# A change to a kernel

A Trainium2 kernel in raw Bass. Each change is traced through the code before it is run; then its result is given, and at the end why.

## The inputs

From the reference program:

~~~python
D_MODEL = 1024
BATCH = 1
SEQ = 256
DEPTH = 1
GRID_W = 64
CTX_LEN = 256
N_MIXERS = 4
N_MOD = 6
EPS = 1e-6
FFN_HIDDEN = -(-8 * D_MODEL // (3 * 256)) * 256
GLA_HEADS = 4
GLA_QK = D_MODEL // 2
GLA_VD = D_MODEL
GLA_DK = GLA_QK // GLA_HEADS
GLA_DV = GLA_VD // GLA_HEADS
GLA_RANK = 16
GLA_GATE_NORM = 16.0
GLA_CHUNK = 64
GLA_IN = 2 * GLA_QK + GLA_VD + D_MODEL + 2 * GLA_RANK
HY_SHORT = 3
HY_BANDS = 16
HY_EMB = 1 + 2 * HY_BANDS
HY_FILTER_DIM = 64
HY_DECAY_TARGET = 1e-2
HY_FAST_DECAY = 0.3
HY_SLOW_DECAY = 1.5
ML_HEADS = 4
ML_INNER = 2 * D_MODEL
ML_DH = ML_INNER // ML_HEADS
ML_BLOCK = 4
ML_NBLOCKS = ML_INNER // ML_BLOCK
ML_CONV = 3
ML_CHUNK = 64
S5_GROUP = 16
S5_GROUPS = D_MODEL // S5_GROUP
S5_STATE = 64
S5_DT_MIN = 1e-3
S5_DT_MAX = 1e-1
N_GLA = (DEPTH + 3) // N_MIXERS
N_HY = (DEPTH + 2) // N_MIXERS
N_ML = (DEPTH + 1) // N_MIXERS
N_S5 = DEPTH // N_MIXERS
CHUNK = 64
A_HEADS = 8
A_DK = 128
A_DV = 128
A_CONV = 4
A_W = A_HEADS * A_DV
B_HEADS = 16
def setup_inputs(seed=0):
    out = dict(first_inputs(seed))
    for name, value in second_inputs(seed + 1).items():
        if name != "x":
            out[name + "_2"] = value
    return out
def setup_inputs(seed=0):
    import zlib
    import numpy as np
    out = dict(_drawn_inputs(seed))
    spreads = {}
    factors = {'gla_norm_g': 5.529,
     'b_ada_2': 3.086,
     'b_gate_2': 8.0,
     'a_log_2': 5.908,
     'norm_a_2': 8.0,
     'rel_bias_2': 5.005,
     'ln1_b_2': 2.781,
     'b_conv_ffn_2': 7.932,
     'ln2_b_2': 2.849}
    for name, (base, spread) in spreads.items():
        noise = np.random.default_rng([zlib.crc32(name.encode()), seed]).standard_normal(out[name].shape)
        drawn = base * np.exp(spread * noise) if base else spread * noise
        out[name] = jnp.asarray(drawn.astype(out[name].dtype))
    for name, factor in factors.items():
        out[name] = (out[name] * factor).astype(out[name].dtype)
    return out
~~~

## The kernel

This version passes the check below. Parts that the changes do not touch are left out, as marked.

~~~python
from contextlib import ExitStack
import concourse.bass as bass
from concourse import mybir
import numpy as np
F32 = mybir.dt.float32
F32R = mybir.dt.float32r
I32 = mybir.dt.int32
ALU = mybir.AluOpType
ACT = mybir.ActivationFunctionType
AX_X = mybir.AxisListType.X
P = 128
D = 1024
KT = D // P
T = 256
# ... lines 15 to 19 left out
GH, GDK, GDV = 4, 128, 256
DH, DDK = 8, 128
BH, BDH = 16, 64
REL = 320
# ... lines 24 to 26 left out
RAW, PARTS, TURNS = 6, 4, 4
LAYERS = [("mod_first", "R", 8), ("gla_k", "S", 2), ("gla_q", "S", 2), ("gla_r", "S", 4),
# ... lines 29 to 35 left out
def plan_stream():
    laid, first, stream, count_of = [], {}, [], {"S": 0, "R": 0, "A": 0}
    turn = 0
    for layer, pattern, count in LAYERS:
        first[layer] = (count_of["S"], turn)
        for n in range(count):
            for kind in pattern:
                if kind == "R":
                    laid.append((kind, n // 2 + 4 * (n % 2)))
                else:
                    laid.append((kind, LAID[layer] + n if kind == "S" and layer in LAID else count_of[kind]))
                stream.append((kind, count_of[kind]))
                count_of[kind] += 1
# ... lines 49 to 56 stand in the diff
           ("ln2_g_2", 8), ("ln2_b_2", 8), ("conv_ffn_2", 132), ("b_conv_ffn_2", 44)]
COL, NCOL = {}, 0
for _name, _n in COLUMNS:
    COL[_name] = NCOL
    NCOL += _n
CONSTANTS, GLA_CONSTANTS, ALL_CONSTANTS = 10, 16, 56
# ... lines 63 to 66 left out
ADDED = [p for p, name in enumerate(SOLVE) if name in ("T2", "T4", "T8", "W")]
# ... lines 68 to 74 left out
for _i in range(8):
    FILL.update({("pair", _i): 70 + 4 * _i, ("rest", _i): 72 + 4 * _i})
FILL.update({("a", 1): 104, ("a", 2): 108, ("a", 3): 112, "ended": 112})
def tended(step):
# ... lines 79 to 87 left out
    return FILL[order[order.index(step) - 1]]
def two_blocks(nc, panels, x, ctx_x, columns, c_rows, w_glr, w_gate, w_beta_a, head_rows, rel_bias, out):
    _, first, stream, halves = plan_stream()
    row_of = {entry: n for n, entry in enumerate(stream)}
    place = {entry: u for u, entry in enumerate(halves)}
    with ExitStack() as ctx:
        def sb(name, shape, dt=F32, scope=ctx):
            return scope.enter_context(nc.sbuf_tensor(name, shape, dt))
        signals = {}
        def S(name):
            if name not in signals:
                signals[name] = ctx.enter_context(nc.semaphore(name))
            return signals[name]
        PB = ctx.enter_context(nc.psum_tensor("panel_banks", [P, TURNS, 512], F32))
        MB = ctx.enter_context(nc.psum_tensor("work_banks", [P, 4, 512], F32))
# ... lines 103 to 105 left out
        xt = sb("x_t", [P, KT, T])
# ... lines 107 to 111 left out
        modc = sb("mod_cols", [P, 48, 2])
        mod2 = sb("mod2_cols", [P, 48])
        sc_a = sb("scale_a", [P, 2, 8])
        gcol = sb("gate_cols", [P, 8])
        rs = sb("rs", [P, 512])
        eps = sb("eps", [P, 4])
        m16t, m16, d32, d64, ident64 = (rs[:, n * 64:n * 64 + 64] for n in range(5))
        dec = sb("g_decay", [P, 8, 4])
        ends = sb("g_ends", [P, 8])
        above = rs[:, T:T + P]
        below = rs[:, T + P:T + 2 * P]
        mod_flat = modc[:].rearrange("p a b -> p (a b)")
# ... lines 124 to 129 left out
        with ExitStack() as scope:
            hhi = sb("act_hi", [P, 16, T], F32R, scope)
            hlo = sb("act_lo", [P, 16, T], F32R, scope)
# ... lines 133 to 136 left out
        def arena(name, size, scope):
            tensor, at = sb(name, [P, size], F32, scope), [0]
            def take(*shape, at_=None):
                n = int(np.prod(shape))
                start = at[0] if at_ is None else at_
                if at_ is None:
                    at[0] += n
# ... lines 144 to 150 left out
            take.at = at
            return take
        WORK = 25600
        with ExitStack() as scope:
# ... lines 155 to 160 left out
            g_a = take(GH, 4, T, at_=take.at[0] - 4096)
            e_at = take.at[0]
# ... lines 163 to 168 left out
            s_at = take.at[0]
# ... lines 170 to 175 left out
            xc = take(KT, T, at_=e_at + 2048)
            sq1 = take(KT, 2 * T, at_=e_at + 4096)
            mod_rows = take(8, 256, at_=GH * T)
            cpad = take(KT, 32, at_=0)
            group_sum = ends[:, 0:2]
            h1 = take(KT, 2 * T, at_=s_at)
# ... lines 182 to 197 left out
        with ExitStack() as scope:
            take = arena("mix_work", WORK, scope)
            m_at = take.at[0]
# ... lines 201 to 210 left out
            t_at = take.at[0]
# ... lines 212 to 225 left out
            bv = take(2, D, at_=m_at + 2048)
            bx = take(BH, T, at_=m_at + 8192)
            bp = take(4, 384, at_=m_at + 12288)
            bpt = take(4, 384, at_=m_at)
            bst = take(4, 8, at_=m_at + 13824)
            ga = take(16, T, at_=m_at + 14336)
# ... lines 232 to 237 stand in the diff
        def _(sp):
            for u, (loaded, n, part) in enumerate(halves):
                if u >= RAW:
                    kind, i, h = halves[u - RAW]
                    if kind != "R":
                        sp.wait_ge(S(RELEASE[kind]), 2 * i + h + 1)
# ... lines 244 to 246 left out
                sp.dma_start(raw[:, u % RAW], panels[row_of[loaded, n]][:, part * HALF:part * HALF + HALF])\
# ... lines 248 to 253 left out
        def _(pool):
# ... lines 255 to 267 left out
            step(pool.memset(cpad, 0.0))
# ... lines 269 to 280 left out
                            keep(v, ALU.is_ge, -(size // 2), [[-size, 64 // size], [0, size]], 1)
                            keep(v, ALU.is_ge, size // 2 - 1, [[0, 64 // size], [-1, size]], 0)
            step(pool.memset(twice_diag[:], 1.0))
            keep(twice_diag[:], ALU.not_equal, 0, [[-1, P]], 1, 2.0)
            step(pool.memset(eps[:, 0:1], EPS_RMS))
            step(pool.memset(eps[:, 1:2], EPS_LN))
# ... lines 287 to 301 stand in the diff
            step(pool.memset(above, 1.0))
            keep(above, ALU.is_ge, -1, [[-1, P]], 1)
            step(pool.memset(below, 1.0))
            keep(below, ALU.is_ge, -1, [[1, P]], -1)
            assert made[0] == GLA_CONSTANTS, made[0]
# ... lines 307 to 313 left out
            for n, b in enumerate((0, 2)):
# ... lines 315 to 321 left out
        def _(pe):
            split = [0]
            turn = [0]
            def parts_of(j, k):
                s = (2 * j + k // 4) % PARTS
                return whi[:, s], wlo[:, s]
            def open_half(j, h):
                pe.wait_ge(S("parts_ready"), 2 * j + h + 1)
            def take_turn():
                t = turn[0]
                turn[0] += 1
                if t >= TURNS:
                    pe.wait_ge(S("panel_evacuated"), t - TURNS + 1)
                return t % TURNS
            def three_pass(out_, weights, moving, start, stop):
                (a_hi, a_lo), (b_hi, b_lo) = weights, moving
                for p, (a, b) in enumerate(((a_hi, b_hi), (a_hi, b_lo), (a_lo, b_hi))):
                    ins = pe.matmul(out_, a, b, start=start and p == 0, stop=stop and p == 2,
                                    skip_group_check=True)
                return ins
            def quarter(j, h, m, b, x_unit, nf=1, ready=None):
                o = PB[:, b[m], :] if nf == 2 else PB[:, b[0], m * T:m * T + T]
                for k in range(4 * h, 4 * h + 4):
                    w0 = k % 4 * 256 + m * P
                    if ready and m == 0:
                        pe.wait_ge(S(ready), k + 1)
                    ins = three_pass(o, tuple(w[:, w0:w0 + P] for w in parts_of(j, k)),
                                     tuple(v[:, x_unit(k):x_unit(k) + nf, :] for v in (hhi, hlo)),
                                     start=(k == 0 and (nf == 2 or m == 0)), stop=(k == KT - 1))
                if m:
                    ins.then_inc(S("multiplied"), 1)
            def panel(j, x_unit, nf=1, ready=None):
                b = [take_turn() for _ in range(nf)]
                for h in range(2):
                    open_half(j, h)
                    for m in range(2):
                        quarter(j, h, m, b, x_unit, nf, ready)
            def token_quarter(j, h, n, b, x_unit, tile):
                unit, t0 = tile
                for k in range(4 * h, 4 * h + 4):
                    ins = three_pass(PB[:, b, (n % 2) * 256:(n % 2) * 256 + 256],
                                     tuple(v[:, x_unit(k) + unit, t0:t0 + P] for v in (hhi, hlo)),
                                     tuple(w[:, k % 4 * 256:k % 4 * 256 + 256] for w in parts_of(j, k)),
                                     start=(k == 0 and n % 2 == 0), stop=(k == KT - 1))
                return ins
            def token_panel(j, x_unit, tiles):
                b = [take_turn() for _ in range(len(tiles) // 2)]
                for h in range(2):
                    open_half(j, h)
                    for n, tile in enumerate(tiles):
# ... lines 372 to 391 stand in the diff
            pe.wait_ge(S("c_ready"), 1)
            row_product(0)
            def input_sum(n, signal):
                pe.wait_ge(S("squares_folded"), n + 1)
                pe.matmul(MB[:, 0, n * T:n * T + T], ones[:, 0:P], sq1[:, 0, n * T:n * T + T], start=True, stop=True)\
                    .then_inc(S(signal), 1)
            input_sum(0, "x_sum")
            row_product(1)
            turn_rows(0)
            input_sum(1, "norm_sum")
            row_product(2)
            row_product(3)
# ... lines 404 to 423 stand in the diff
            for k in range(KT):
                for g in range(4):
                    ins = pe.matmul(MB[32 * g:32 * g + 32, 0, 0:P], wgl[:, k, :], h1[:, k, g * P:g * P + P],
                                    start=(k == 0), stop=(k == KT - 1))
                    if k == KT - 1:
# ... lines 429 to 441 left out
            for h in range(2):
                open_half(j, h)
                for m in range(2):
                    quarter(j, h, m, b, pair, 2)
# ... lines 446 to 449 left out
            for _ in range(6):
                panel(j, pair)
# ... lines 452 to 461 left out
            def lat_scores():
                pe.wait_ge(S("lat_keys"), 1)
                for h in range(GH):
                    pe.wait_ge(S("ctx_weights"), h + 1)
                    for n, (key, query) in enumerate(((g_k1[:, h, 0:P], g_q1[:, h, 0:P]), (g_k2[:, 0, h, :], g_q2[:, 0, h, :]),
# ... lines 467 to 486 left out
            def gla_norm(h):
                pe.wait_ge(S("gla_squares"), h + 1)
                for v in range(2):
                    ins = pe.matmul(PB[:, h // 2, (h % 2) * T:(h % 2) * T + T], ones[:, 0:P], g_sq[:, h, v, :],
# ... lines 491 to 493 left out
            for i in range(4):
                token_panel(j, pair, [(0, 0), (0, P), (1, 0), (1, P)])
# ... lines 496 to 513 left out
            def idle_products(n):
                for _ in range(n):
                    pe.matmul(MB[:, 3, 0:T], hhi[:, 8, 0:P], hhi[:, 9, :], start=True, stop=True)
            def norm_part(name, count, r, src, bank=0, signal="norm_sum", tiles=1):
                pe.wait_ge(S(name), count + r + 1)
                for k in range(2 * r, 2 * r + tiles):
                    ins = pe.matmul(MB[:, bank, 0:T], ones[:, 0:P], src[:, k, :], start=(k == 0),
# ... lines 521 to 535 left out
            for r in range(4):
                if r == 0:
                    pe.wait_ge(S("norm_factor"), 2)
# ... lines 539 to 543 left out
            def project_hidden(j, first_turn, name):
                turn[0] = first_turn
                banks = {}
                def part(f, m):
# ... lines 548 to 559 left out
                for i in range(11):
                    f = 2 * i
                    if i == 0:
                        tile(0, range(6))
                        tile(1, range(6))
                        for n in range(2):
                            tile(n, (6, 7)).then_inc(S("multiplied"), 1)
                    elif i < 10:
                        for n in range(2):
                            tile(f + n, range(KT)).then_inc(S("multiplied"), 1)
                    else:
# ... lines 571 to 573 left out
                        for m in range(KT):
                            for n in range(2):
                                ins = part(f + n, m)
                                if m == KT - 1:
                                    ins.then_inc(S("multiplied"), 1)
# ... lines 579 to 583 left out
            pe.wait_ge(S("norm_factor"), 3)
# ... lines 585 to 587 left out
            for i in range(12):
# ... lines 589 to 600 left out
                pe.wait_ge(S("norm_factor"), 4)
# ... lines 602 to 614 left out
            def fill(step):
                while filled[0] < FILL.get(step, 0):
# ... lines 617 to 625 left out
                    else:
                        ins = token_quarter(j + q // 4, q // 2 % 2, q % 2, held[0], single, (0, q % 2 * P))
                        if q % 2:
                            ins.then_inc(S("multiplied"), 1)
# ... lines 630 to 650 left out
            def solve_step(t, p):
# ... lines 652 to 658 left out
                elif p - 1 in ADDED:
                    pe.wait_ge(S(f"added{t}"), ADDED.index(p - 1) + 1)
# ... lines 661 to 757 left out
            def band_out(i):
# ... lines 759 to 763 left out
                for n in range(2):
                    for m, r in enumerate(HALVES):
                        o = PB[r, out_bank[0], i % 2 * T:i % 2 * T + T]
# ... lines 767 to 775 left out
            for i in range(8):
# ... lines 777 to 779 left out
                fill(("pair", i))
# ... lines 781 to 810 left out
        def _(act):
# ... lines 812 to 814 left out
            act.dma_start(xt[:], x).then_inc(S("x_landed"), 16)
            act.dma_start(xc, ctx_x).then_inc(S("ctx_landed"), 16)
# ... lines 817 to 823 left out
            def upper_half(v):
                while done[0] <= min(v, 2 * N_SPLIT - 1):
                    v_, (j, h) = done[0], divmod(done[0], 2)
                    u = place["S", j, h]
                    act.wait_ge(S(f"landed{u % RAW}"), 16 * (u // RAW + 1))
                    if v_ >= PARTS:
                        act.wait_ge(S("multiplied"), v_ - PARTS + 1)
                    act.activation(whi[:, v_ % PARTS, :], raw[:, u % RAW, :], ACT.Copy)\
                        .then_inc(S("upper_ready"), 1)
                    done[0] += 1
            def upper_parts(j):
                upper_half(2 * j + 1)
            def product(j):
                upper_half(2 * j + 4)
                act.wait_ge(S("multiplied"), 2 * j + 2)
            def factor(out_, sums, n, which, name):
                then(act.activation(out_, sums, ACT.Ln, scale=1.0 / n, bias=eps[:, which:which + 1]))
                act.activation(out_, out_, ACT.Exp, scale=-0.5).then_inc(S(name), 1)
# ... lines 842 to 844 left out
            act.wait_ge(S("columns_landed"), 16)
            act.wait_ge(S("constants"), 1)
            act.activation(cpad.rearrange("p k c -> p c k")[:, 0:2, :], cols[:, 0:16].rearrange("p (a b) -> p a b", a=2), ACT.Silu)\
                .then_inc(S("c_ready"), 1)
            exp_table()
# ... lines 850 to 866 stand in the diff
            act.wait_ge(S("x_landed"), 16)
            act.activation(sq1[:, 4:8, 0:T], xt[:, 4:8], ACT.Square).then_inc(S("input_squares"), 1)
            act.wait_ge(S("constants"), CONSTANTS)
            act.wait_ge(S("x_sum"), 1)
            factor(rs[:, 0:T], MB[:, 0, 0:T], D, 0, "x_factor")
            act.wait_ge(S("ctx_landed"), 16)
            act.activation(sq1[:, 0:4, T:2 * T], xc[:, 0:4], ACT.Square).then_inc(S("input_squares"), 1)
            read_rows(1)
# ... lines 875 to 890 stand in the diff
            act.dma_start(w_ba[:], w_beta_a).then_inc(S("small_landed"), 16)
            act.dma_start(hrow, head_rows).then_inc(S("small_landed"), 16)
            upper_parts(1)
            turn = 0
            def bank():
                nonlocal turn
                turn += 1
                return PB[:, (turn - 1) % TURNS, :]
            def pair(b):
                return b.rearrange("p (a b) -> p a b", a=2)
            def evacuate_keys(i):
                for m in range(2):
                    act.activation(g_k[:, 2 * i + m, :], bank(), ACT.Copy).then_inc(S("panel_evacuated"), 1)
# ... lines 904 to 906 left out
            def soft(d):
# ... lines 908 to 910 left out
                then(act.activation(e4, e4, ACT.Exp, scale=-1.0))
                upper_half(6 + d)
                act.activation(e4, e4, ACT.Ln, bias=eps[:, 2:3]).then_inc(S("gate_soft"), 1)
            def decays(d):
                act.wait_ge(S("cumulated"), d + 1)
                q4, k4, dec4 = g_q1[:, 4 * d:4 * d + 4, :], g_k1[:, 4 * d:4 * d + 4, :], dec[:, 4 * d:4 * d + 4, :]
                act.activation(k4, q4, ACT.Exp, scale=-1 / 16).then_inc(S("gate_exp"), 1)
                act.activation(dec4, dec4, ACT.Exp, scale=1 / 16)
                act.activation(q4, q4, ACT.Exp, scale=1 / 16)
                for i in range(4 * d, 4 * d + 4):
                    ins = act.activation(g_k3[:, i, :], g_x[:, i, T:2 * T], ACT.Exp, scale=-1 / 16, bias=ends[:, i:i + 1])
                ins.then_inc(S("gate_exp"), 1)
            def evacuate_queries(i):
                act.wait_ge(S("multiplied"), 2 * j + 2)
                act.activation(g_q[:, 2 * i:2 * i + 2, :], pair(bank()), ACT.Copy).then_inc(S("panel_evacuated"), 1)
            soft(0)
            soft(1)
            upper_half(8)
            product(1)
            evacuate_keys(1)
            upper_half(9)
            j = 2
            evacuate_queries(0)
            upper_half(10)
            decays(0)
            upper_half(11)
            j = 3
            evacuate_queries(1)
            upper_half(14)
            decays(1)
            upper_half(15)
            j = 4
            for i in range(4):
                product(j)
                act.activation(g_r[:, 2 * i:2 * i + 2, :], pair(bank()), ACT.Silu).then_inc(S("panel_evacuated"), 1)
# ... lines 946 to 953 left out
            def gla_factor(n):
                act.wait_ge(S("gla_norm_sum"), n + 1)
                factor(g_rs[:, 2 * n:2 * n + 2, :].rearrange("p a b -> p (a b)"), PB[:, n, :], GDV, 0, "gla_factor")
            for i in range(4):
                if i < 2:
                    product(j)
                act.wait_ge(S("multiplied"), 2 * j + 2)
                for m in range(2):
                    act.activation(g_v[:, 2 * m:2 * m + 2, i * GDV:i * GDV + GDV], pair(bank()), ACT.Copy)\
# ... lines 963 to 966 left out
                for h in range(GH):
                    if i == 0:
                        act.wait_ge(S("ctx_scores"), h + 1)
                        act.activation(g_a[:, h, 2:4, :], pair(MB[:, h, :]), ACT.Copy).then_inc(S("ctx_weights"), 1)
                    elif i == 1:
                        act.wait_ge(S("lat_scores"), h + 1)
                        act.activation(g_a[:, h, 0:2, :], pair(MB[:, h, :]), ACT.Copy).then_inc(S("lat_weights"), 1)
# ... lines 974 to 979 left out
            def upper_tiles(name, src, done_name, base=0, ready=0, bias=None):
                for k in range(KT):
                    act.wait_ge(S(name), ready + k + 1)
                    if bias is None:
                        ins = act.activation(hhi[:, base + k, :], src(k), ACT.Copy)
                    else:
                        ins = act.activation(hhi[:, base + k, :], src(k), ACT.Identity, bias=bias(k))
                    ins.then_inc(S(done_name), 1)
            for k in range(KT):
# ... lines 989 to 992 left out
                act.activation(hhi[:, k, :], g_o[:, k // 2, k % 2, :], ACT.Copy).then_inc(S("gla_hi"), 1)
            upper_parts(13)
            def evacuate_scaled(b, r, scale):
                act.activation(sq2[:, 2 * r:2 * r + 2, :], pair(b), ACT.Square).then_inc(S("squares"), 1)
# ... lines 997 to 1001 left out
            for i in range(4):
                if i < 2:
                    product(j)
                act.wait_ge(S("multiplied"), 2 * j + 2)
# ... lines 1006 to 1022 left out
            def hidden_upper(i, name):
                act.wait_ge(S(name), i + 1)
                act.activation(fhi[:, i, :], f_g[:, i % 2, :], ACT.Copy).then_inc(S("panel_evacuated"), 1)
# ... lines 1026 to 1041 left out
            def hidden_out(count, r):
                if r < 3:
                    act.wait_ge(S("hidden_out"), 3 * count + r + 1)
                else:
                    act.wait_ge(S("multiplied"), 2 * j)
            act.wait_ge(S("gains_ready"), 2)
            for r in range(4):
                hidden_out(0, r)
                b = bank()
                act.activation(sq2[:, 2 * r:2 * r + 2, :], pair(b), ACT.Square).then_inc(S("squares"), 1)
# ... lines 1052 to 1058 left out
            for r in range(4):
# ... lines 1060 to 1063 left out
                for k in (2 * r, 2 * r + 1):
                    act.wait_ge(S("h3_ready"), k + 1)
                    act.activation(hhi[:, k, :], h3[:, k, :], ACT.Copy).then_inc(S("h3_hi"), 1)
            upper_parts(j + 1)
            def delta_rows():
                act.wait_ge(S("beta_a_sum"), 2)
                act.activation(hb[:, 1, :], MB[0:DH, 0, 0:T], ACT.Exp, scale=-1.0)
                act.activation(hm[:, 4, :], MB[32:40, 0, 0:T], ACT.Abs, bias=hrow[:, 1:2]).then_inc(S("rows_act"), 1)
# ... lines 1072 to 1075 left out
            for i in range(12):
                product(j)
                b = bank()
                for m in range(2):
                    ins = act.activation(cy[:, i % 2, m, :], b[:, m * T:m * T + T], ACT.Identity,
                                         scale=col("conv_a_2", 72 + 2 * i + m))
# ... lines 1082 to 1104 left out
            def tend(step):
                while 2 * taken[0] + 2 <= tended(step):
# ... lines 1107 to 1109 left out
                    if g % 2:
                        act.wait_ge(S("multiplied"), 2 * j + g + 1)
# ... lines 1112 to 1126 left out
            act.activation(rs2, all_banks, ACT.Ln, bias=eps[:, 0:1]).then_inc(S("sums_read"), 1)
            act.wait_ge(S("sums_read"), 1)
            act.activation(rs2, rs2, ACT.Exp, scale=-0.5).then_inc(S("qk_factor"), 1)
            tend("k_sums")
            act.wait_ge(S("qk_sums"), 2)
            act.activation(rsq, all_banks, ACT.Ln, bias=eps[:, 0:1]).then_inc(S("sums_read"), 1)
# ... lines 1133 to 1136 left out
            act.activation(rsq, rsq, ACT.Exp, scale=-0.5).then_inc(S("qk_factor"), 1)
# ... lines 1138 to 1140 left out
            for p in range(len(SOLVE)):
                for t in range(2):
                    dst = {"A": s_a, "N2": s_w, "N2T": s_n, "N4": s_nt, "N4T": s_w, "N8": s_n, "T": s_nt, "U": s_w}\
                        .get(SOLVE[p])
                    if dst:
                        act.wait_ge(S(f"solve_product{t}"), 2 * p + 2 if p < 15 else p + 16)
                        r = slice(0, P) if p < 15 else slice(64 * (p - 15), 64 * (p - 15) + 64)
                        act.activation(flat(dst[t][r]), MB[r, 2 * t + p % 2, :], ACT.Copy).then_inc(S(f"copied{t}"), 1)
# ... lines 1149 to 1158 left out
            for c, name in enumerate(("begun", "corrected")):
                act.wait_ge(S("corrected"), c + 1)
                act.activation(vn[c], flat(MB[:, 0:2, :]), ACT.Copy).then_inc(S("v_new"), 1)
                if c:
                    act.wait_ge(S("band_masked"), 1)
                    src = bass.AP(rel_bias.tensor, 0, [[1, 64], [REL, BH], [1, T]])
                    act.dma_start(bx[64:128, :, :], src).then_inc(S("bias_landed"), 16)
                    src = bass.AP(rel_bias.tensor, 0, [[1, 64], [REL, BH], [1, T - 64]])
                    act.dma_start(bx[0:64, :, 64:T], src).then_inc(S("bias_landed"), 16)
# ... lines 1168 to 1170 left out
            for b in range(4):
                act.wait_ge(S("delta_out"), b + 1)
                act.activation(odq[:, 2 * b:2 * b + 2, :], pair(MB[:, b, :]), ACT.Square).then_inc(S("delta_squares"), 1)
# ... lines 1174 to 1188 left out
            for i in range(8):
# ... lines 1190 to 1192 left out
                act.activation(bpt[:, 2 * (i % 2):2 * (i % 2) + 2, :], MB[:, 2:4, 0:384], ACT.Copy).then_inc(S("probs_turned"), 1)
# ... lines 1194 to 1196 left out
                if i == 6:
                    act.wait_ge(S("band_scores"), BH)
                    act.wait_ge(S("delta_gated"), 2)
                    act.activation(flat(hhi[:, 8:16, :]), flat(od), ACT.Copy).then_inc(S("oa_hi"), 1)
                if i % 2:
                    act.wait_ge(S("band_out"), 2 * i + 2)
                    act.activation(ob[:, i - 1:i + 1, :], pair(bank()), ACT.Copy).then_inc(S("panel_evacuated"), 1)
                if i == 7:
                    act.wait_ge(S("multiplied"), 2 * j + 48)
                    act.wait_ge(S("panel_evacuated"), first["branch_a"][1])
                    act.activation(flat(hhi[:, 0:8, :]), flat(ob), ACT.Copy).then_inc(S("ob_hi"), 1)
# ... lines 1208 to 1219 left out
            for i in range(4):
                product(j)
                act.activation(yb[:, 2 * i:2 * i + 2, :], pair(bank()), ACT.Copy).then_inc(S("panel_evacuated"), 1)
# ... lines 1223 to 1230 left out
            for i in range(4):
                product(j)
                b = bank()
                for m in range(2):
                    f = 2 * i + m
                    ins = act.activation(y3[:, f, :], b[:, m * T:m * T + T], ACT.Identity,
                                         scale=mod2[:, 16 + f:17 + f])
# ... lines 1238 to 1240 left out
            def layer_norm(count):
                act.wait_ge(S("ln_sum"), count)
                act.activation(rs[:, 0:T], MB[:, 0, 0:T], ACT.Copy, scale=1.0 / D).then_inc(S("ln_mean"), 1)
# ... lines 1244 to 1250 left out
            upper_tiles("ln_scaled", lambda k: h2[:, k, :], "h4_hi", bias=lambda k: sc_a[:, 0, k:k + 1])
            for i in range(22):
                product(j)
                b = bank()
                for m in range(2):
                    ins = act.activation(f_u[:, i % 2, m, :], b[:, m * T:m * T + T], ACT.Identity,
                                         scale=col("conv_ffn_2", 88 + 22 * m + i),
                                         bias=col("b_conv_ffn_2", 22 * m + i))
# ... lines 1259 to 1262 left out
                if 6 <= i < 6 + KT:
                    act.wait_ge(S("ln_scaled"), KT + i - 5)
                    act.activation(xt[:, i - 6, :], y3[:, i - 6, :], ACT.Identity, bias=col("ln1_b_2", i - 6))\
# ... lines 1266 to 1275 left out
            for r in range(4):
                hidden_out(1, r)
                b = bank()
                for m in range(2):
                    f = 2 * r + m
                    ins = act.activation(y3[:, f, :], b[:, m * T:m * T + T], ACT.Identity,
                                         scale=mod2[:, 40 + f:41 + f])
                ins.then_inc(S("panel_evacuated"), 1)
            layer_norm(2)
            for k in range(KT):
                act.wait_ge(S("ln_scaled"), 2 * KT + k + 1)
                act.activation(f_out[:, k, :], y3[:, k, :], ACT.Identity, bias=col("ln2_b_2", k)).then_inc(S("out_ready"), 1)
        @block.vector
        def _(dve):
# ... lines 1290 to 1295 left out
            def lower_half(v):
                while done[0] <= min(v, 2 * N_SPLIT - 1):
                    v_, (j, h) = done[0], divmod(done[0], 2)
                    u = place["S", j, h]
                    dve.wait_ge(S("upper_ready"), v_ + 1)
                    dve.tensor_tensor(wlo[:, v_ % PARTS, :], raw[:, u % RAW, :],
                                      whi[:, v_ % PARTS, :].bitcast(F32), ALU.subtract)\
                        .then_inc(S("parts_ready"), 1)
                    done[0] += 1
            def lower_parts(j):
                lower_half(2 * j + 1)
# ... lines 1307 to 1315 left out
            def accumulate_half():
# ... lines 1317 to 1321 left out
                dst = modc[:, 16 + f, 0:1] if f < 32 else mod2[:, f - 32:f - 31]
                dve.wait_ge(S(f"landed{u % RAW}"), 16 * (u // RAW + 1))
                dve.tensor_tensor_reduce(raw[:, u % RAW, :], raw[:, u % RAW, :], cwide[:], 1.0, 0.0,
                                         ALU.mult, ALU.add, dst).then_inc(S("accumulated"), 1)
# ... lines 1326 to 1329 left out
            then(dve.tensor_tensor(group_sum, ident[:, 0:2], ident[:, 32:34], ALU.add))
            then(dve.tensor_tensor(group_sum, group_sum, ident[:, 64:66], ALU.add))
            then(dve.tensor_tensor(group_sum, group_sum, ident[:, 96:98], ALU.add))
            dve.wait_ge(S("columns_landed"), 16)
            dve.wait_ge(S("x_landed"), 16)
            def fold_input(n, src, mine):
                part = slice(n * T, n * T + T)
                then(dve.tensor_tensor(sq1[:, mine, part], src[:, mine], src[:, mine], ALU.mult))
                dve.wait_ge(S("input_squares"), n + 1)
                then(dve.tensor_tensor(sq1[:, 0:4, part], sq1[:, 0:4, part], sq1[:, 4:8, part], ALU.add))
                then(dve.tensor_tensor(sq1[:, 0:2, part], sq1[:, 0:2, part], sq1[:, 2:4, part], ALU.add))
                dve.tensor_tensor(sq1[:, 0, part], sq1[:, 0, part], sq1[:, 1, part], ALU.add).then_inc(S("squares_folded"), 1)
            fold_input(0, xt[:], slice(0, 4))
            dve.wait_ge(S("ctx_landed"), 16)
            fold_input(1, xc, slice(4, 8))
            def h1_scale(q):
                f = 2 * q
# ... lines 1347 to 1375 stand in the diff
            dve.tensor_copy(glr, MB[:, 0, 0:P]).then_inc(S("glr_ready"), 1)
            lower_half(4)
            def gate_bias(d):
                dve.wait_ge(S("gate_sum"), 4 * d + 4)
                for i in range(4):
                    dve.tensor_scalar(g_x[:, 4 * d + i, :].rearrange("p (a b) -> p a b", a=4), MB[:, :, i * P:i * P + P],
                                      col("gla_b_gate", 4 * d + i), None, ALU.add).then_inc(S("gate_biased"), 1)
            gate_bias(0)
            lower_half(5)
            gate_bias(1)
            lower_half(6)
            dve.wait_ge(S("constants"), GLA_CONSTANTS)
            def cumulate(d):
# ... lines 1389 to 1391 left out
                if d:
                    lower_half(9)
                x4 = x4 if d == 0 else x4[:, ::-1]
                for n in range(2):
                    v = slice(n * D, n * D + D)
                    ins = dve.tensor_tensor_scan(x4[:, v], resets[:, v], x4[:, v], 0.0, ALU.mult, ALU.add)
                    if n == 0:
                        lower_half(7 + 3 * d)
                then(ins)
                lower_half(8 + 3 * d)
# ... lines 1402 to 1419 left out
            lower_half(12)
            dve.wait_ge(S("panel_evacuated"), 4)
            decay_keys(0)
            lower_half(14)
            then(decay_keys(1))
            lower_half(15)
# ... lines 1426 to 1430 left out
            lower_half(16)
# ... lines 1432 to 1465 left out
            then(dve.tensor_tensor(modc[:, 16:40, 0], modc[:, 16:40, 0], col("mod_b", 16, 24), ALU.add))
            dve.tensor_tensor(gcol[:], modc[:, 16:24, 0], col("norm_g", 8, 8), ALU.mult)\
                .then_inc(S("gains_ready"), 1)
            def lower_tile(k, src, name, base=0, bias=None):
                dve.wait_ge(S(name + "_hi"), k + 1)
                hi, lo = hhi[:, base + k, :].bitcast(F32), hlo[:, base + k, :]
                if bias is None:
# ... lines 1473 to 1495 left out
            def fold(wait_for, count, name):
                dve.wait_ge(S(wait_for), count)
                r = (count - 1) % 4
                dve.tensor_tensor(sq2[:, 2 * r, :], sq2[:, 2 * r, :], sq2[:, 2 * r + 1, :], ALU.add).then_inc(S(name), 1)
# ... lines 1500 to 1506 left out
            def add_normed(r):
                dve.wait_ge(S("dve_step"), steps[0])
                dve.tensor_tensor(group(xt, r), group(xt, r), group(y1, r), ALU.add).then_inc(S("x_new"), 1)
            def normed(count, r):
                if r == 0:
                    dve.wait_ge(S("norm_factor"), count)
# ... lines 1513 to 1523 left out
            dve.wait_ge(S("norm_factor"), 3)
# ... lines 1525 to 1625 left out
            for b, ti, tj, row, op in ((0, 0, 0, 0, ALU.subtract), (2, 1, 1, 0, ALU.subtract), (1, 1, 0, 2, ALU.add)):
                dve.tensor_tensor(dm[:, :, b * P:b * P + P], eg[:, :, ti * P:ti * P + P],
                                  over_tokens(gl_tok[:, row, tj, :], P), op).then_inc(S("decay_diff"), 1)
# ... lines 1629 to 1752 left out
            def merge(i):
                dve.wait_ge(S("panel_evacuated"), first["branch_b"][1] + i + 1)
                then(dve.tensor_tensor(group(yb, i), group(yb, i), ga[:, 8 + 2 * i:10 + 2 * i, :], ALU.mult))
                dve.tensor_tensor(group(ya, i), group(ya, i), group(yb, i), ALU.add).then_inc(S("merged"), 1)
            def residual(turn, r):
                dve.wait_ge(S("panel_evacuated"), turn + r + 1)
                then(dve.scalar_tensor_tensor(group(y3, r), group(xt, r), ALPHA, group(y3, r), ALU.mult, ALU.add))
                dve.tensor_tensor(sq2[:, 2 * r, :], y3[:, 2 * r, :], y3[:, 2 * r + 1, :], ALU.add).then_inc(S("ln_in"), 1)
# ... lines 1761 to 1901 left out
~~~

## The check

Each version is built for the chip and then run in the instruction-level simulator with its race detector on. The run must end, and the outputs must be finite and agree with the reference within bounds. A version can fail by a data race, a semaphore race, a deadlock, NaN or inf, wrong values, a read of memory that it has not written, or a refusal by the build. The simulator fills memory that was never written with NaN and refuses most reads of bytes that still belong to an earlier tile.

## Change 1, to the kernel above

~~~diff
--- before.py
+++ after.py
@@ -49,8 +49,9 @@
         turn += {"gla_k": 2 * count, "gla_v": 2 * count, "mod_first": 0, "mods": 0, "ffn_in": 22, "ffn_out": 4, "ffn_out_rest": 0, "down_rest": 0, "band_q": 2 * count,
                  "down": 4, "gates": count + BH // 4}.get(layer, count)
     halves = [(kind, i, h) for kind, i in stream for h in range(2)]
-    halves.remove(("S", 0, 0))
-    halves.insert(halves.index(("R", 6, 0)), ("S", 0, 0))
+    for part, row in ((0, 4), (1, 7)):
+        halves.remove(("S", 0, part))
+        halves.insert(halves.index(("R", row, 0)), ("S", 0, part))
     return laid, first, stream, halves
 COLUMNS = [("c", 8), ("c_ctx", 8), ("mod_b", 48), ("norm_g", 32), ("gla_b_gate", 8), ("gla_norm_g", 2),
            ("b_ada_2", 48), ("b_gate_2", 16), ("conv_a_2", 96), ("norm_a_2", 1), ("ln1_g_2", 8), ("ln1_b_2", 8),
@@ -232,6 +233,8 @@
             ya = take(KT, T, at_=m_at + 18432)
             yb = take(KT, T, at_=m_at + 20480)
             ob = take(KT, T, at_=m_at + 22528)
+        def row_bank(a):
+            return PB[:, a % TURNS] if a not in (4, 5) else MB[:, a - 2]
         rows_dram = nc.dram_tensor("delta_rows", (DH, 2 * T), F32)
         block = ctx.enter_context(nc.Block())
         @block.sync
@@ -287,15 +290,11 @@
             step(pool.memset(eps[:, 2:3], 1.0))
             step(pool.memset(wgp, 0.0))
             assert made[0] == CONSTANTS, made[0]
+            pool.wait_ge(S("mods_read"), 3)
             for g in range(4):
                 for d in range(2):
                     pool.dma_start(wgp[32 * g + 16 * d:32 * g + 16 * d + 16, 512 * d:512 * d + 512], w_gate[d])\
                         .then_inc(S("gate_w_landed"), 16)
-            for n, (name, src) in enumerate((("x_factor", xt[:]), ("norm_factor", xc))):
-                pool.wait_ge(S(name), 1)
-                for k in range(KT):
-                    pool.tensor_tensor(h1[:, k, n * T:n * T + T], src[:, k, :], rs[:, n * T:n * T + T], ALU.mult)\
-                        .then_inc(S("h1_scaled"), 1)
             pool.wait_ge(S("h1_lo"), KT)
             step(pool.memset(resets, 1.0))
             step(pool.memset(resets.rearrange("p (a b) -> p a b", b=T)[:, :, 0], 0.0))
@@ -372,20 +371,25 @@
                         ins = token_quarter(j, h, n, b[n // 2], x_unit, tile)
                     ins.then_inc(S("multiplied"), 1)
             def row_product(a):
-                if a >= TURNS:
+                if a > 5:
                     pe.wait_ge(S("rows_read"), a - TURNS + 1)
                 for h in range(2):
                     u = place["R", a, h]
                     pe.wait_ge(S(f"landed{u % RAW}"), 16 * (u // RAW + 1))
                     for g in range(4):
-                        pe.matmul(PB[32 * g:32 * g + 32, a % TURNS, 0:256], cpad[:, 4 * h + g, :],
+                        pe.matmul(row_bank(a)[32 * g:32 * g + 32, 0:256], cpad[:, 4 * h + g, :],
                                   raw[:, u % RAW, g * 256:g * 256 + 256], start=(h == 0), stop=(h == 1))\
                             .then_inc(S(f"rows{g}"), 1)
             def turn_rows(q):
+                if q:
+                    pe.wait_ge(S("norm_factor"), 1)
+                if q > 1:
+                    pe.wait_ge(S("mods_read"), q - 1)
                 for a in (2 * q, 2 * q + 1):
                     pe.wait_ge(S("rows_read"), a + 1)
                     for m in range(2):
-                        o = MB[:, (q + 1) % 4, 4 * (a % 2) + 2 * m:4 * (a % 2) + 2 * m + 2]
+                        at = 8 * q + 4 * (a % 2) + 2 * m
+                        o = MB[:, (q + 1) % 2, at:at + 2]
                         rows = slice(m * P, m * P + P)
                         ins = pe.matmul(o, mod_rows[:, a, rows], group_sum, start=True, stop=True)
                 ins.then_inc(S("rows_turned"), 1)
@@ -404,20 +408,29 @@
             turn_rows(1)
             row_product(4)
             row_product(5)
-            turn_rows(2)
-            row_product(6)
-            row_product(7)
             pair = lambda k: 2 * k
             j = 0
             b = [take_turn() for _ in range(2)]
-            open_half(j, 0)
-            quarter(j, 0, 0, b, pair, 2, "h1_lo")
-            pe.wait_ge(S("norm_factor"), 1)
+            def key_tile(k):
+                if k % 4 == 0:
+                    open_half(0, k // 4)
+                pe.wait_ge(S("h1_lo"), k + 1)
+                for m in range(2):
+                    w0 = k % 4 * 256 + m * P
+                    ins = three_pass(PB[:, b[m], :], tuple(w[:, w0:w0 + P] for w in parts_of(0, k)),
+                                     tuple(v[:, 2 * k:2 * k + 2, :] for v in (hhi, hlo)),
+                                     start=(k == 0), stop=(k == KT - 1))
+                if k % 4 == 3:
+                    ins.then_inc(S("multiplied"), 1)
+            key_tile(0)
+            row_product(6)
+            turn_rows(2)
+            key_tile(1)
+            row_product(7)
+            key_tile(2)
             turn_rows(3)
-            quarter(j, 0, 1, b, pair, 2)
-            open_half(j, 1)
-            for m in range(2):
-                quarter(j, 1, m, b, pair, 2, "h1_lo")
+            for k in range(3, KT):
+                key_tile(k)
             j += 1
             pe.wait_ge(S("small_landed"), 16)
             pe.wait_ge(S("mods_read"), 4)
@@ -850,17 +863,15 @@
             def read_rows(a):
                 for g in range(4):
                     act.wait_ge(S(f"rows{g}"), 2 * a + 2)
-                act.activation(mod_rows[:, a, :], PB[:, a % TURNS, 0:256], ACT.Copy).then_inc(S("rows_read"), 1)
+                act.activation(mod_rows[:, a, :], row_bank(a)[:, 0:256], ACT.Copy).then_inc(S("rows_read"), 1)
+            def h1_shift(q, s):
+                for k in (2 * q, 2 * q + 1):
+                    act.wait_ge(S("h1_scaled"), 2 * q + 2 * s + k + 1)
+                    o = h1[:, k, s * T:s * T + T]
+                    act.activation(o, o, ACT.Identity, bias=modc[:, k, s:s + 1]).then_inc(S("h1_ready"), 1)
             def h1_upper(q):
-                act.wait_ge(S("mods_read"), q + 1)
                 for k in (2 * q, 2 * q + 1):
-                    act.wait_ge(S("h1_scaled"), KT + k + 1)
-                    o = h1[:, k, T:2 * T]
-                    act.activation(o, o, ACT.Identity, scale=sc_a[:, 1, k:k + 1], bias=modc[:, k, 1:2])\
-                        .then_inc(S("h1_ready"), 1)
-                for k in (2 * q, 2 * q + 1):
-                    act.wait_ge(S("h1_ready"), k + 1)
-                    act.wait_ge(S("h1_x"), k + 1)
+                    act.wait_ge(S("h1_ready"), 2 * q + 3 + k)
                     act.activation(hhi[:, 2 * k:2 * k + 2, :].rearrange("p a b -> p (a b)"), h1[:, k, :], ACT.Copy)\
                         .then_inc(S("h1_hi"), 1)
             read_rows(0)
@@ -875,16 +886,24 @@
             act.wait_ge(S("norm_sum"), 1)
             factor(rs[:, T:2 * T], MB[:, 0, T:2 * T], D, 0, "norm_factor")
             read_rows(2)
+            h1_shift(0, 0)
             read_rows(3)
+            h1_shift(0, 1)
+            upper_half(0)
             h1_upper(0)
             read_rows(4)
+            h1_shift(1, 0)
+            h1_shift(1, 1)
             read_rows(5)
             h1_upper(1)
-            upper_half(0)
+            read_rows(6)
+            upper_half(1)
+            h1_shift(2, 0)
+            h1_shift(2, 1)
             h1_upper(2)
-            read_rows(6)
             read_rows(7)
-            upper_half(1)
+            h1_shift(3, 0)
+            h1_shift(3, 1)
             h1_upper(3)
             act.dma_start(cwide[:], bass.AP(c_rows.tensor, 0, [[0, P], [1, D]])).then_inc(S("c_landed"), 16)
             act.wait_ge(S("small_landed"), 16)
@@ -1347,29 +1366,30 @@
                 dve.wait_ge(S("rows_turned"), q + 1)
                 for n in range(2):
                     ins = dve.tensor_tensor(modc[:, 8 * n + f:8 * n + f + 2, :],
-                                            MB[:, (q + 1) % 4, 4 * n:4 * n + 4].rearrange("p (a b) -> p a b", b=2),
+                                            MB[:, (q + 1) % 2, 8 * q + 4 * n:8 * q + 4 * n + 4].rearrange("p (a b) -> p a b", b=2),
                                             over_tokens(col("mod_b", 8 * n + f, 2), 2), ALU.add)
                 then(ins)
                 dve.scalar_tensor_tensor(sc_a[:, :, f:f + 2], modc[:, 8 + f:10 + f, :].rearrange("p k s -> p s k"), 1.0,
                                          over_tiles(col("norm_g", f, 2), 2), ALU.add, ALU.mult).then_inc(S("mods_read"), 1)
                 dve.wait_ge(S("mods_read"), q + 1)
-                for k in (f, f + 1):
-                    dve.wait_ge(S("h1_scaled"), k + 1)
-                    o = h1[:, k, 0:T]
-                    dve.tensor_scalar(o, o, sc_a[:, 0, k:k + 1], modc[:, k, 0:1], ALU.mult, ALU.add).then_inc(S("h1_x"), 1)
+                for n, (name, src) in enumerate((("x_factor", xt[:]), ("norm_factor", xc))):
+                    dve.wait_ge(S(name), 1)
+                    for k in (f, f + 1):
+                        dve.scalar_tensor_tensor(h1[:, k, n * T:n * T + T], src[:, k, :], sc_a[:, n, k:k + 1],
+                                                 rs[:, n * T:n * T + T], ALU.mult, ALU.mult).then_inc(S("h1_scaled"), 1)
             def h1_lower(q):
                 for k in (2 * q, 2 * q + 1):
                     dve.wait_ge(S("h1_hi"), k + 1)
                     lower(flat(hlo[:, 2 * k:2 * k + 2, :]), h1[:, k, :], flat(hhi[:, 2 * k:2 * k + 2, :]), "h1_lo")
             h1_scale(0)
+            lower_half(0)
             h1_lower(0)
             h1_scale(1)
             h1_lower(1)
-            lower_half(0)
             h1_scale(2)
+            lower_half(1)
             h1_lower(2)
             h1_scale(3)
-            lower_half(1)
             h1_lower(3)
             lower_parts(1)
             dve.wait_ge(S("glr_sum"), 4)
~~~

### Trace

1. The hunks, in order.
- `plan_stream`: ("S",0,0) goes before ("R",4,0), ("S",0,1) before ("R",7,0); `place` and the `raw` slots shift.
- `row_bank`: rows 4, 5 go to `MB[:, 2]`, `MB[:, 3]`; the rest to `PB[:, a % 4]`.
- Pool: the `wgp` DMAs wait `mods_read` 3; the `h1` multiplies leave, with their `x_factor` and `norm_factor` waits.
- `row_product` waits `rows_read` only for a > 5. `turn_rows` writes `MB[:, (q + 1) % 2]` at 8q, with new waits.
- PE: `key_tile(k)` replaces `quarter` for j = 0, interleaved with rows 6, 7 and turns 2, 3.
- ACT: new `h1_shift`, shorter `h1_upper`, new order.
- DVE: `h1_scale` writes `h1` itself; `lower_half(0)` and `lower_half(1)` move earlier.

2. Slots, RAW = 6. The order is u0..7 = R0..R3, u8 = S00, u9,10 = R4, u11,12 = R5, u13,14 = R6, u15 = S01, u16,17 = R7, u18,19 = S10, S11. Slot u reuses u − 6. S00 needs (R,1,0) consumed, R6's halves need (R,3,1) and S00 released, S01 needs (R,4,0), R7 needs (R,4,1) and (R,5,0). The SP wait for kind "R" is left out (lines 244 to 246). S00 is released after ACT `upper_half(0)` and DVE `lower_half(0)`, both placed before anything that needs row 6.

3. Banks of the key tiles. Turns 0, 1 give b = [0, 1], with no `panel_evacuated` wait. `key_tile(0)` writes PB0 and PB1 after `h1_lo` 1. That follows `h1_hi` 1 from `h1_upper(0)`, which waits `h1_ready` 3, hence `h1_scaled` 3, hence `rows_turned` 1, which followed `rows_read` 2. Rows 0 and 1 were read. Rows 6, 7 use PB2, PB3 and wait `rows_read` 3 and 4, the reads of rows 2 and 3. The open group in PB0/PB1 sees no foreign `start=True`, because the interleaved products write PB2, PB3, MB1 and MB0.

4. MB2 and MB3. Does anything else hold them early? The old turns used `(q + 1) % 4` and have moved off. Rows 4, 5 are the first printed writers, so no wait is needed, and `read_rows(4)` waits `rows{g}` 10. The later gate products over all MB banks come after `turn_rows(2)`, which waited `rows_read` 6.

5. MB1 and MB0 under `turn_rows`. q = 0 writes MB1 columns 0..8, q = 1 MB0 8..16, q = 2 MB1 16..24, q = 3 MB0 24..32. The DVE reads `8 * q + 4 * n`, equal to `at` for a % 2 = n, m = 0. The Trainium skill, "PSUM — Partial Sum Buffer", has two engines colliding on one bank even at different columns, so each write needs the bank's last reader finished.
- q = 1: ACT reads MB0 in both `factor` calls. `norm_factor` 1 fires on the Exp that follows `then(Ln)`, and `x_factor`'s Ln ran earlier on the same FIFO queue. Closed by `pe.wait_ge(S("norm_factor"), 1)`.
- q = 2: the DVE's q = 0 reads of MB1 precede `then(ins)` and `mods_read` 1, which is waited.
- q = 3: `mods_read` 2 covers the q = 1 reads of MB0.
- `wgl` products into MB0: `mods_read` 4 covers the q = 3 reads.

6. Counts. The DVE increments `h1_scaled` in the order (n0,f), (n0,f+1), (n1,f), (n1,f+1), so tile (s,k) is number 4q + 2s + (k − 2q) + 1 = 2q + 2s + k + 1, as `h1_shift` waits. For q = 0: 1, 2, 3, 4; for q = 3, s = 1, k = 7: 16. `h1_ready` follows the same numbering; `2q + 3 + k` is the (s = 1, k) entry: 3, 4 for q = 0, 15, 16 for q = 3. Each semaphore has one incrementing engine now. `modc` bias reads are covered through `h1_scaled`, which follows `mods_read` q + 1. `multiplied` still gains one at k = 3 and one at k = 7. `parts_of(0, k)` and `w0` match `quarter`.

7. Does the interleave deadlock? PE in sequence: `turn_rows(1)` needs `rows_read` 4; ACT does `h1_shift(0,0)` first, needing `h1_scaled` 2, which needs `rows_turned` 1 and `x_factor`. `key_tile(0)` needs `parts_ready` 1 and `h1_lo` 1: ACT `upper_half(0)`, `h1_upper(0)`, DVE `lower_half(0)`, `h1_lower(0)`, none waiting on later PE work. `turn_rows(2)` needs `rows_read` 6: ACT passes `h1_shift(1, ·)`, fed by `rows_turned` 2. `key_tile(1)` needs `h1_lo` 2, done. `row_product(7)` needs u16, u17, freed by rows 4, 5. `key_tile(2)` needs `h1_lo` 3 from `h1_upper(1)`, before `read_rows(6)`. `turn_rows(3)` needs `rows_read` 8: ACT passes `upper_half(1)` (u15 landed), `h1_shift(2, ·)` (`rows_turned` 3), `h1_upper(2)`, then `read_rows(7)`. DVE order `h1_scale(2)`, `lower_half(1)`, `h1_lower(2)` agrees. No cycle forms.

8. Values. Before: (x·rs)·sc + shift. Now `(src * sc_a) * rs`, then the Identity adds the shift. Both halves use `modc[:, k, s]` and `sc_a[:, n, k]` as before; only rounding order moves. All operands are fp32 SBUF from partition 0.

9. Removed pool waits. `rs[:, T:2T]` aliases `above` and `below`, memset by Pool after `h1_lo` 8. The DVE's last `rs` read (q = 3) increments `h1_scaled` 16, then `h1_ready`, `h1_hi` 8, `h1_lo` 8, so the overwrite is ordered. `h1` may alias `sq1`, but each DVE write waits a factor that follows its PE sum. Does an n = 0 write, behind `x_factor` only, overlap the context half of `sq1`, read by `input_sum(1)`? `sq1` spans e_at + 4096 to e_at + 8192, and s_at comes from lines 163 to 168, left out. The old Pool loop wrote all eight n = 0 tiles behind the same single wait, and the new writes also follow the DVE's own `fold_input(1)`.

10. PB2 at j = 1. Turns 2, 3 take PB2, PB3 without a wait; the reads of rows 6, 7 are covered by `rows_read` 8 in `turn_rows(3)`. The delayed `wgp` DMAs are still counted on `gate_w_landed`, and `mods_read` 3 depends on nothing later in Pool's queue. The `wgl` products follow `key_tile(7)`, which waited `h1_lo` 8, so all of `h1` is final.

11. Slot semaphores. `landed{u % RAW}` waits use `place` on both sides, so the reorder carries through. S releases keep their order, S00 then S01, and the R rows stay in sequence 0..7.

12. Weighing. No printed line leaves a bank, a count or an alias unordered, and no cycle closes. The riskiest new access is `turn_rows(1)` writing MB0 beside ACT's reads of the norm sums, closed by `pe.wait_ge(S("norm_factor"), 1)`; next is `key_tile(0)` into PB1, closed through `h1_lo` 1. Remaining doubt sits in the unprinted SP release for "R" and the arena offsets. The forecast is a pass.

Verdict before the run: it passes the check (chance of passing: 66 in 100).

### Result

The version passed the check. It also gave the right result on a Trainium2 chip.

## Why change 1 passed

A near version failed with a data race:

~~~text
PsumBankConflict: PSUM bank conflict (core 0): PE WRITE(work_banks) and the earlier DVE READ(work_banks) both use PSUM bank 5, partitions 0-31, and nothing orders them: the earlier instruction is DVE instruction #13 and engine PE is only synchronized with DVE instructions through #11.
Prior Instruction I-11049 : DVE TensorTensor out=[dt.float32@mod_cols_set+16:[[96, 128], [1, 4]]] in=[dt.float32@work_banks_set+516:[[2048, 128], [1, 4]], dt.float32@columns_set+24:[[475, 128], [1, 2], [0, 2]]] op=AluOpType.add  update:S[dve_step]++1
[cut]
~~~

From that version to this one:

~~~diff
--- before.py
+++ after.py
@@ -382,9 +382,13 @@
                             .then_inc(S(f"rows{g}"), 1)
             def turn_rows(q):
+                if q:
+                    pe.wait_ge(S("norm_factor"), 1)
+                if q > 1:
+                    pe.wait_ge(S("mods_read"), q - 1)
                 for a in (2 * q, 2 * q + 1):
                     pe.wait_ge(S("rows_read"), a + 1)
                     for m in range(2):
                         at = 8 * q + 4 * (a % 2) + 2 * m
-                        o = MB[:, 1, at:at + 2]
+                        o = MB[:, (q + 1) % 2, at:at + 2]
                         rows = slice(m * P, m * P + P)
                         ins = pe.matmul(o, mod_rows[:, a, rows], group_sum, start=True, stop=True)
@@ -1363,5 +1367,5 @@
                 for n in range(2):
                     ins = dve.tensor_tensor(modc[:, 8 * n + f:8 * n + f + 2, :],
-                                            MB[:, 1, 8 * q + 4 * n:8 * q + 4 * n + 4].rearrange("p (a b) -> p a b", b=2),
+                                            MB[:, (q + 1) % 2, 8 * q + 4 * n:8 * q + 4 * n + 4].rearrange("p (a b) -> p a b", b=2),
                                             over_tokens(col("mod_b", 8 * n + f, 2), 2), ALU.add)
                 then(ins)
~~~

The weak place is `turn_rows`. Rows 4 and 5 took `MB[:, 2]` and `MB[:, 3]` through `row_bank`, so the four turns no longer have a bank each. The rule comes from the Trainium skill, "PSUM — Partial Sum Buffer": two engines on one bank and quadrant collide even at different columns, so the guard is per bank.

The near version wrote every turn to `MB[:, 1]` at columns `8 * q` with no wait on the DVE. The message reports a PE write to bank 5 against I-11049, a DVE read of `work_banks` into `mod_cols`. Offset 516 is 512 + 4, so `MB[:, 1]`, columns 4 to 8: the n = 1 read of `h1_scale(0)`. The write is cut from the message; it is likely `turn_rows(1)`, which waited only on ACT's `rows_read`. Message and skill page agree.

Before the change, `(q + 1) % 4` gave each turn its own bank. The passing version alternates with `(q + 1) % 2`, so turn 1 writes `MB[:, 0]` and no longer meets the reported DVE read of `MB[:, 1]`. `pe.wait_ge(S("mods_read"), q - 1)` holds turns 2 and 3 until the DVE has read the same bank two turns earlier, and `pe.wait_ge(S("norm_factor"), 1)` keeps turn 1 off `MB[:, 0]` while ACT reads the sums. Dropping either wait alone is not run.

The trace in hindsight. Step 5 decided it: it checked each `turn_rows` write against the bank's last reader, the place where the near version raced. Step 3 rests on the link "waits `h1_ready` 3, hence `h1_scaled` 3". The third `h1_ready` comes from tile s = 1, k = 0, in `h1_shift(0, 1)`, which waits 2·0 + 2·1 + 0 + 1 = 3, so the count stands; 

Steps 2 and 9 rested on left-out lines: the SP release for "R", the offset `s_at`. Step 9 also leaned on the old Pool loop. The pass under the race detector and the right chip result leave those doubts without a fault.

To carry over. When a change makes successive matmul outputs share a PSUM bank, check for each write that PE waits on a semaphore raised after the bank's last DVE or ACT read; separate columns in the bank give no protection.
